# A change to a kernel

A Trainium2 kernel in Tile. Each change is traced through the code before it is run; then its result is given, and at the end why.

## The inputs

From the reference program:

~~~python
D_MODEL = 2048
BATCH = 1
SEQ = 512
DEPTH = 2
HEAD_DIM_A = 128
N_HEADS_A = D_MODEL // (2 * HEAD_DIM_A)
WIDTH_A = N_HEADS_A * HEAD_DIM_A
CONV_K = 5
CHUNK = 64
WIDTH_B = D_MODEL // 2
S5_GROUP_CH = 16
N_GROUPS_B = WIDTH_B // S5_GROUP_CH
S5_STATE = 64
DT_MIN = 0.001
DT_MAX = 0.1
RMS_EPS = 1e-6
COL_QKV = 3 * WIDTH_A
COL_ZA = WIDTH_A
COL_BETA = 2 * N_HEADS_A
COL_ALPHA = 2 * N_HEADS_A
COL_U = WIDTH_B
COL_ZB = WIDTH_B
COL_GATES = 2 * D_MODEL
PROJ_WIDTH = COL_QKV + COL_ZA + COL_BETA + COL_ALPHA + COL_U + COL_ZB + COL_GATES
SPLIT_POINTS = list(np.cumsum([COL_QKV, COL_ZA, COL_BETA, COL_ALPHA, COL_U, COL_ZB]).tolist())
kernel_name = "hybrid_gdn_s5_bidir_encoder"
~~~

The reference program's inputs, by name, type and shape:

~~~text
x: float32 [1, 512, 2048]
ln_g: float32 [2, 2048]
w_in: float32 [2, 2048, 10272]
conv_w: float32 [2, 5, 3072]
a_log: float32 [2, 2, 8]
dt_bias: float32 [2, 2, 8]
head_norm_g: float32 [2, 128]
lam_re: float32 [2, 2, 64, 64]
lam_im: float32 [2, 2, 64, 64]
log_dt: float32 [2, 2, 64]
b_re: float32 [2, 2, 64, 64, 16]
b_im: float32 [2, 2, 64, 64, 16]
c_re: float32 [2, 2, 64, 16, 64]
c_im: float32 [2, 2, 64, 16, 64]
d_skip: float32 [2, 1024]
w_glu: float32 [2, 1024, 1024]
b_glu: float32 [2, 1024]
w_pa: float32 [2, 1024, 2048]
w_pb: float32 [2, 1024, 2048]
b_gate: float32 [2, 4096]
w_out: float32 [2, 2048, 2048]
final_g: float32 [2048]
~~~

## The kernel

This version passes the check below. Parts that the changes do not touch are left out, as marked.

~~~python
from contextlib import ExitStack, nullcontext
import numpy as np
import concourse.bass as bass
import concourse.tile as tile
from concourse import mybir
from concourse._compat import with_exitstack
F32 = mybir.dt.float32
F32R = mybir.dt.float32r
I32 = mybir.dt.int32
AF = mybir.ActivationFunctionType
ALU = mybir.AluOpType
AX = mybir.AxisListType
PSUM = bass.MemoryType.PSUM
DRAM = bass.MemoryType.DRAM
D = 2048
SEQ = 512
DEPTH = 2
KT = D // 128
NH = 8
CH = 64
NCH = SEQ // CH
EPS = 1e-6
NG = 64
T_U, T_Q, T_K, T_V, T_ZA, T_ZB, T_GA, T_GB, N_CT = 0, 8, 16, 24, 32, 40, 48, 64, 80
MAGIC = 12582912.0
PRIO = 30000
XIN = 3
RAW = 2
CLB = 4
MB = 1
KFB = 1
N_Z0 = 46
YIN = 6
FILLS = (2, 3, 4)
X0 = 12
RGB = 2
WARM = 8
START_ENGINES = {mybir.EngineType.PE, mybir.EngineType.DVE, mybir.EngineType.Activation, mybir.EngineType.SP}
START = ("x0 h0 w0,0,4 s0 p0,1 x1 h1 p0,1 s1 w1,0,8 p1,2 x2 x3 h2 p0,1 p1,1 h3 p0,1 p1,1 s2 w0,4,4 "
# ... lines 40 to 44 left out
def _bc(ap, shape):
    return ap.to_broadcast(shape)
def _split(nc, hi, lo, src):
    nc.scalar.copy(out=hi, in_=src)
    nc.vector.tensor_tensor(out=lo, in0=src, in1=hi.bitcast(F32), op=ALU.subtract)
def _rsqrt(nc, pool, out, a, tag, bufs=None):
    shape = list(a.shape)
    t = pool.tile(shape, F32, name="rt_" + tag, tag=tag, bufs=bufs)
    nc.scalar.activation(out=t, in_=a, func=AF.Sqrt)
    nc.vector.reciprocal(out=out, in_=t)
    nc.vector.tensor_tensor(out=t, in0=out, in1=out, op=ALU.mult)
    nc.vector.tensor_tensor(out=t, in0=t, in1=a, op=ALU.mult)
    nc.vector.tensor_scalar(out=t, in0=t, scalar1=-0.5, scalar2=1.5, op0=ALU.mult, op1=ALU.add)
    nc.vector.tensor_tensor(out=out, in0=out, in1=t, op=ALU.mult)
def _dense(c, w, nk, hi, lo):
    gen = _dense_steps(c, w, nk, hi, lo)
    while True:
        try:
            next(gen)
        except StopIteration as e:
            return e.value
def _weights(c, w):
    n = w.shape[1]
    with c.tc.high_priority(offset=PRIO):
        raw = c.stage.tile([128, 8, 128], F32, name="w_raw", tag="w_raw", bufs=RAW)[:, 0:n]
        c.nc.sync.dma_start(out=raw, in_=w)
        wh = c.stage.tile([128, 8, 128], F32R, name="w_hi", tag="w_hi")[:, 0:n]
        wl = c.stage.tile([128, 8, 128], F32R, name="w_lo", tag="w_lo")[:, 0:n]
        _split(c.nc, wh, wl, raw)
    return wh, wl
class _Fill:
    def __init__(self, gen):
        self.gen = gen
    def run(self, n=None):
        while n is None or n > 0:
            if next(self.gen, self) is self:
                return
            n = n and n - 1
def _steps(c, acc, nk, unit, hi, lo):
    k = 0
    while k < nk:
        wh, wl = unit(k)
        for q in range(wh.shape[1]):
            c.nc.tensor.matmul(acc, wh[:, q, :], lo(k), start=k == 0, stop=False)
            c.nc.tensor.matmul(acc, wh[:, q, :], hi(k), start=False, stop=False)
            c.nc.tensor.matmul(acc, wl[:, q, :], hi(k), start=False, stop=k == nk - 1)
            k += 1
            yield
def _dense_steps(c, w, nk, hi, lo, unit=None, pool=None):
    acc = (pool or c.psd).tile([128, SEQ], F32, name="acc", tag="acc")
    yield from _steps(c, acc, nk, unit or (lambda k: _weights(c, w[:, k:k + 8, :])), hi, lo)
    return acc
def _sum_sq(c, ps, acc, t0, n, first):
    for t in range(n):
        c.nc.tensor.matmul(ps[:, t:t + 1], acc[:, (t0 + t) * 128:(t0 + t + 1) * 128], c.ones,
                           start=first and t == 0, stop=True, skip_group_check=True)
def _rsqrt_mean(c, ps, n):
    a = c.tmp.tile([128, 4], F32, name="ss_a", tag="ss_a")[:, 0:n]
    c.nc.vector.tensor_scalar(out=a, in0=ps, scalar1=1.0 / D, scalar2=EPS, op0=ALU.mult, op1=ALU.add)
    r = c.tmp.tile([128, 4], F32, name="ss_r", tag="ss_r")[:, 0:n]
    c.nc.gpsimd.tensor_tensor(out=r, in0=a, in1=_bc(c.mhalf, [128, n]), op=ALU.pow)
    return r
def _spread(c, pb, r, n):
    for t in range(n):
        c.nc.tensor.matmul(pb[:, t * 128:(t + 1) * 128], _bc(r[:, t:t + 1], [128, 128]), c.ident, start=True, stop=True)
def _rstd(c, acc, out):
    ps = c.psq.tile([128, 4], F32, name="ps_ss", tag="psq")
    _sum_sq(c, ps, acc, 0, 4, True)
    r = _rsqrt_mean(c, ps, 4)
    pb = c.psq.tile([128, SEQ], F32, name="ps_sb", tag="psq")
    _spread(c, pb, r, 4)
    c.nc.scalar.copy(out=out, in_=pb)
def _scaled_parts(c, x, g, hi, lo):
    c.nc.scalar.activation(out=hi, in_=x, func=AF.Copy, scale=g)
    c.nc.vector.scalar_tensor_tensor(out=lo, in0=x, scalar=g, in1=hi.bitcast(F32), op0=ALU.mult, op1=ALU.subtract)
def _add_squares(c, pool, k, x, acc):
    if k == 0:
        c.nc.scalar.activation(out=acc, in_=x, func=AF.Square)
    else:
        sq = pool.tile([128, SEQ], F32, name="sq", tag="t1")
        c.nc.scalar.activation(out=sq, in_=x, func=AF.Square)
        c.nc.vector.tensor_tensor(out=acc, in0=acc, in1=sq, op=ALU.add)
def _gates(c, w, hi, lo):
    nc = c.nc
    acc = c.psd.tile([128, SEQ], F32, name="acc", tag="acc")[0:64]
    with c.tc.high_priority(offset=PRIO):
        raw = c.stage.tile([128, KT, 32], F32, name="w_raw", tag="w_raw", bufs=RAW)
        nc.sync.dma_start(out=raw, in_=w)
        ws = c.stage.tile([128, KT, 64], F32R, name="w_hi", tag="w_hi")
# ... lines 134 to 137 left out
    with c.tc.high_priority(offset=PRIO):
        s = c.tmp.tile([128, SEQ], F32, name="ba", tag="t2")[0:64]
        nc.vector.tensor_tensor(out=s, in0=acc, in1=c.rstd[0:64], op=ALU.mult)
        ba = c.psq.tile([128, SEQ], F32, name="ps_ba", tag="psq")
        nc.tensor.matmul(ba, c.sum2, s, start=True, stop=True)
    return ba
def _rows(c, l, ba):
    nc = c.nc
    i = c.i
    with c.tc.tile_pool(name=f"rows{l}", bufs=1, side="right", reuse_waits="tile") as rp:
        A, B = slice(64, 128), slice(0, 64)
        par = rp.tile([128, 2], F32, name="dt_par")
        chmask = rp.tile([128, SEQ], F32, name="chmask")
        c.q.dma_start(out=chmask, in_=i["chmask"])
        c.q.dma_start(out=par, in_=i["dt_par"][l])
        beta = rp.tile([64, SEQ], F32, name="beta")
        nc.scalar.activation(out=beta, in_=ba[B], func=AF.Sigmoid)
        for d in range(2):
            c.q.dma_start(out=c.d_beta[l][d], in_=beta[32 * d:32 * d + 8, :])
        nega = rp.tile([128, 1], F32, name="nega")
        nc.scalar.activation(out=nega[A], in_=par[A, 1:2], func=AF.Exp)
        nc.vector.tensor_scalar(out=nega[A], in0=nega[A], scalar1=-1.0, scalar2=None, op0=ALU.mult)
        x = rp.tile([128, SEQ], F32, name="sp_x")
        nc.vector.tensor_scalar(out=x[A], in0=ba[A], scalar1=par[A, 0:1], scalar2=None, op0=ALU.add)
        e = rp.tile([128, SEQ], F32, name="sp_e")
        nc.scalar.activation(out=e[A], in_=x[A], func=AF.Abs)
        nc.scalar.activation(out=e[A], in_=e[A], func=AF.Exp, scale=-1.0)
        s = rp.tile([128, SEQ], F32, name="sp_s")
        nc.vector.tensor_scalar(out=s[A], in0=e[A], scalar1=2.0, scalar2=None, op0=ALU.add)
        nc.vector.reciprocal(out=s[A], in_=s[A])
        nc.vector.tensor_tensor(out=s[A], in0=s[A], in1=e[A], op=ALU.mult)
        s2 = e
        nc.vector.tensor_tensor(out=s2[A], in0=s[A], in1=s[A], op=ALU.mult)
        p = rp.tile([128, SEQ], F32, name="sp_p")
        nc.vector.tensor_scalar(out=p[A], in0=s2[A], scalar1=2.0 / 17, scalar2=None, op0=ALU.mult)
        for m in (15, 13, 11, 9, 7, 5, 3):
            nc.vector.scalar_tensor_tensor(out=p[A], in0=p[A], scalar=2.0 / m, in1=s2[A], op0=ALU.add, op1=ALU.mult)
        nc.vector.scalar_tensor_tensor(out=p[A], in0=p[A], scalar=2.0, in1=s[A], op0=ALU.add, op1=ALU.mult)
        nc.vector.scalar_tensor_tensor(out=p[A], in0=x[A], scalar=0.0, in1=p[A], op0=ALU.max, op1=ALU.add)
        R = rp.tile([128, SEQ], F32, name="r_tr")
        nc.vector.tensor_scalar(out=R[A], in0=p[A], scalar1=nega[A], scalar2=None, op0=ALU.mult)
        gc = x
        nc.vector.tensor_tensor_scan(out=gc[64:96, :], data0=chmask[64:96, :], data1=R[64:96, :], initial=0.0,
                                     op0=ALU.mult, op1=ALU.add)
        nc.vector.tensor_tensor_scan(out=gc[96:128, ::-1], data0=chmask[96:128, :], data1=R[96:128, ::-1],
                                     initial=0.0, op0=ALU.mult, op1=ALU.add)
        eg = s
        nc.scalar.activation(out=eg[A], in_=gc[A], func=AF.Exp)
        nc.scalar.copy(out=c.egr[B], in_=eg[A])
        nc.vector.tensor_tensor(out=c.egr[A], in0=eg[A], in1=c.egr[B].bitcast(F32), op=ALU.subtract)
        gv = gc.rearrange("p (n c) -> p n c", c=CH)
        dv = e.rearrange("p (n c) -> p n c", c=CH)
        for lo_, at in ((64, CH - 1), (96, 0)):
            S = slice(lo_, lo_ + 32)
            nc.vector.tensor_tensor(out=dv[S], in0=_bc(gv[S, :, at:at + 1], [32, NCH, CH]), in1=gv[S], op=ALU.subtract)
        nc.scalar.activation(out=R[B], in_=e[A], func=AF.Exp)
        ps = c.psq.tile([128, SEQ], F32, name="ps_rt", tag="psq")
        for t in range(4):
            nc.tensor.transpose(ps[:, t * 128:(t + 1) * 128], R[:, t * 128:(t + 1) * 128], c.ident)
        nc.vector.tensor_copy(out=c.gtok.rearrange("p t r -> p (t r)"), in_=ps)
        g = c.gtok[:, :, 64:128].rearrange("p t (d r) -> p t d r", d=2)[:, :, :, 0:8]
        gp = [c.gpart[:, q].rearrange("p t (d r) -> p t d r", d=2) for q in range(2)]
        for d in range(2):
            nc.scalar.copy(out=c.gph[:, :, d], in_=g[:, :, d])
            nc.vector.tensor_copy(out=gp[0][:, :, d], in_=c.gph[:, :, d].bitcast(F32))
            nc.vector.tensor_tensor(out=gp[1][:, :, d], in0=g[:, :, d], in1=gp[0][:, :, d], op=ALU.subtract)
def _halves(c, out, w, x, start, stop):
    for r in (slice(0, 64), slice(64, 128)):
        c.nc.tensor.matmul(out[r], w[:, r], x, start=start, stop=stop)
def _exp_poly(nc, pool, out, x, tag):
    shape = list(x.shape)
    n = pool.tile(shape, F32, name=f"ex_n{tag}", tag="ex_n")
    r = pool.tile(shape, F32, name=f"ex_r{tag}", tag="ex_r")
    p = pool.tile(shape, F32, name=f"ex_p{tag}", tag="ex_p")
    V = nc.vector
# ... lines 213 to 225 left out
def _sincos(nc, pool, s_out, c_out, x, tag):
    shape = list(x.shape)
    V = nc.vector
    mk = lambda nm: pool.tile(shape, F32, name=f"{nm}{tag}", tag=nm)
# ... lines 230 to 247 left out
    cq, sq = n, r2
# ... lines 249 to 260 left out
def _s5_tables(c, l):
    nc, tc, i = c.nc, c.tc, c.i
    V = nc.vector
    LOH, HIH = slice(0, 64), slice(64, 128)
    with tc.tile_pool(name=f"s5t_{l}", bufs=1, reuse_waits="tile") as pp, \
            tc.tile_pool(name=f"pst_{l}", bufs=1, space=PSUM, reuse_waits="tile") as pst:
        lam = pp.tile([128, 3, 64], F32, name="lam_in")
        b_in = pp.tile([128, 2, 128, 16], F32, name="b_in")
# ... lines 269 to 272 left out
        mk = lambda nm: pp.tile([128, 64], F32, name=nm)
        re, im, ld = lam[:, 0], lam[:, 1], lam[:, 2]
        dt, t0, t1, mag = mk("p_dt"), mk("p_t0"), mk("p_t1"), mk("p_mag")
        w = pp.tile([128, 4, 2, 64], F32, name="p_w")
# ... lines 277 to 300 left out
        ps = pst.tile([128, 4, 128], F32, name="ps_w")
        for k in range(4):
            nc.tensor.transpose(ps[:, k], w[:, k].rearrange("g r p -> g (r p)"), c.ident)
        lr = pp.tile([128, 9, 128], F32, name="lam_r")
        lq = pp.tile([128, 9, 128], F32, name="lam_q")
        f = pp.tile([128, 2, 128], F32, name="p_f")
        V.memset(lr[:, 0], 1.0)
        V.memset(lq[:, 0], 0.0)
        nc.scalar.copy(out=lr[:, 1], in_=ps[:, 0])
        nc.scalar.copy(out=lq[:, 1], in_=ps[:, 1])
        nc.scalar.copy(out=f, in_=ps[:, 2:4])
        p0 = pp.tile([128, 4, 128], F32, name="p_w0")
        p1 = pp.tile([128, 4, 128], F32, name="p_w1")
# ... lines 314 to 323 left out
        te = pp.tile([128, 2, 8, 128], F32, name="lam_e")
        to = pp.tile([128, 2, 9, 128], F32, name="lam_o")
        l8 = pp.tile([128, 3, 2, 2, NG], F32, name="lam_8")
# ... lines 327 to 351 left out
def _s5(ctx, c, l):
    nc, tc, i = c.nc, c.tc, c.i
    V = nc.vector
    HG = NG // 2
    _s5_tables(c, l)
    pss = ctx.enter_context(tc.tile_pool(name=f"pss{l}", bufs=3, space=PSUM, reuse_waits="tile"))
    LOH, HIH = slice(0, 64), slice(64, 128)
    for hf in range(2):
        with ExitStack() as es:
            sp = es.enter_context(tc.tile_pool(name=f"s5_{l}_{hf}", bufs=1, reuse_waits="tile"))
            H = sp.tile([128, 2, HG, 65], F32, name="h_st")
            lo_ = sp.tile([128, 2, 9, 64], F32, name="lam_o")
            bp = sp.tile([128, 65, 16], F32, name="b_bar")
            l8 = sp.tile([128, 3, 2, 2, HG], F32, name="lam_8")
            es2 = ExitStack()
            wk = es2.enter_context(tc.tile_pool(name=f"s5e_{l}_{hf}", bufs=2, reuse_waits="tile"))
            le = wk.tile([128, 2, 8, 64], F32, name="lam_e", bufs=1)
            bs = wk.tile([128, 64, 16], F32, name="b_swap", bufs=1)
# ... lines 370 to 379 left out
            def gen(out, a, b, lam, cs, kn):
                W = [128, 8, kn, 16]
                t = wk.tile([128, 8, 9, 16], F32, name="g_t", tag="g_t", bufs=1)[:, :, 0:kn, :]
                p, q = [lam[:, z, :, cs].rearrange("p k g -> p g k").unsqueeze(3) for z in range(2)]
                V.tensor_tensor(out=out, in0=_bc(a.unsqueeze(2), W), in1=_bc(p, W), op=ALU.mult)
                V.tensor_tensor(out=t, in0=_bc(b.unsqueeze(2), W), in1=_bc(q, W), op=ALU.mult)
                V.tensor_tensor(out=out, in0=out, in1=t, op=ALU.add)
            def load_u(j):
                u = wk.tile([128, 8, 64], F32, name="u_ch", tag="u_ch")
                c.q.dma_start(out=u.rearrange("p g n -> p (g n)"),
                              in_=c.d_u[l][j].rearrange("s (c g) n -> (s c) (g n)", g=8))
                return u
            h0 = H[:, 0, 0, 0:1]
            for q in range(8):
# ... lines 394 to 397 left out
                E = wk.tile([128, 8, 8, 16], F32, name="e_m", tag="e_m")
                gen(E, bp[:, cs], bs[:, cs], le, cs, 8)
                et = wk.tile([128, 2, 4, 128], F32, name="e_t", tag="e_t")
                pt = [pss.tile([128, 4, 128], F32, name="ps_et", tag="ps") for _ in range(2)]
# ... lines 402 to 406 left out
                pe = pss.tile([128, 2, 4, 64], F32, name="ps_e", tag="ps")
# ... lines 408 to 414 left out
            wk = es.enter_context(tc.tile_pool(name=f"s5o_{l}_{hf}", bufs=2, reuse_waits="tile"))
            def advance(out, x, lam, a, b):
                lr_, li_ = lam
                V.tensor_tensor(out=a, in0=lr_, in1=x, op=ALU.mult)
                V.tensor_tensor(out=b[LOH], in0=li_[HIH], in1=x[HIH], op=ALU.mult)
                V.tensor_tensor(out=b[HIH], in0=li_[LOH], in1=x[LOH], op=ALU.mult)
                V.tensor_tensor(out=a, in0=a, in1=b, op=ALU.add)
                V.tensor_tensor(out=out, in0=out, in1=a, op=ALU.add)
            def both(n):
                base = H[:, 0, 0, n:n + 1]
                return bass.AP(tensor=base.tensor, offset=base.offset,
                               ap=[list(base.ap[0]), [HG * 65 + 64 - 2 * n, 2], [65, HG]])
            def many(first, k, step, count):
                m = {8: 0, 16: 1}[k]
                for d in range(2):
                    for g0 in range(0, HG, 16):
                        gs = slice(g0, g0 + 16)
                        at = lambda n: H[:, d, gs, n:n + (count - 1) * step + 1:step] if d == 0 else \
                            H[:, d, gs, 64 - n - (count - 1) * step:65 - n:step]
                        t = wk.tile([128, 2, 576], F32, name="st_m", tag="g_t", bufs=1)
                        W = [128, 16, count]
                        a, b = [t[:, z, 0:16 * count].rearrange("p (g n) -> p g n", g=16) for z in range(2)]
                        advance(at(first), at(first - k // 8), [_bc(l8[:, m, z, d, gs].unsqueeze(2), W) for z in range(2)], a, b)
            many(2, 8, 2, 31)
            many(4, 16, 4, 15)
            for n in range(4, 60, 4):
                t = wk.tile([128, 2, 2, HG], F32, name="st_t", tag="g_t", bufs=1)
# ... lines 442 to 445 left out
            def kernels(jl):
                j = hf * 4 + jl
                u = load_u(j)
                ci = wk.tile([128, 2, 2, 8, 16], F32, name="c_in", tag="c_in", bufs=1)
                c.q.dma_start(out=ci, in_=i["s5_c"][l, j])
                nc.scalar.mul(out=ci[HIH], in_=ci[HIH], mul=-1.0)
                kf = wk.tile([128, 2, 15, 16], F32, name="k_f", tag="k_f", bufs=KFB)
                V.tensor_tensor(out=kf[:, :, 7], in0=_bc(c.eye16.unsqueeze(1), [128, 2, 16]),
                                in1=_bc(c.dsk[:, j * 2:j * 2 + 2].unsqueeze(2), [128, 2, 16]), op=ALU.mult)
                C = []
                pk = pss.tile([128, 2, 2, 8, 16], F32, name="ps_k", tag="ps")
                for q in range(2):
                    cs = slice(jl * 16 + q * 8, jl * 16 + q * 8 + 8)
                    cm = wk.tile([128, 8, 9, 16], F32, name=f"c_l{q}", tag="c_l", bufs=CLB)
                    gen(cm, ci[:, 0, q], ci[:, 1, q], lo_, cs, 9)
                    C.append(cm)
                    for d in range(2):
                        for g in range(4):
                            at = cs.start + 4 * d + g
                            nc.tensor.matmul(pk[32 * g:32 * g + 32, d, q], bp[:, at:at + 2].rearrange("p g c -> p (g c)"),
                                             cm[:, 4 * d + g, d:d + 8, :], start=True, stop=True)
                nc.scalar.copy(out=kf[:, :, 8:15], in_=pk[:, 0, :, 1:8])
                nc.scalar.copy(out=kf[:, :, 0:7], in_=pk[:, 1, :, 0:7])
                V.tensor_tensor(out=kf[:, :, 7], in0=kf[:, :, 7], in1=pk[:, 0, :, 0], op=ALU.add)
                V.tensor_tensor(out=kf[:, :, 7], in0=kf[:, :, 7], in1=pk[:, 1, :, 7], op=ALU.add)
                c.q.dma_start(out=c.d_k[l][j].rearrange("q g c k -> (g c) q k"), in_=kf.rearrange("p q k c -> p q (k c)"))
                M = wk.tile([128, 8, 8, 16], F32, name="m_l", tag="m_l", bufs=MB)
                for s_ in range(8):
                    c.q.dma_start(out=M[s_ * 16:(s_ + 1) * 16].rearrange("p g t c -> p g (t c)"),
                                  in_=c.d_k[l][j][:, :, 0:16, (7 - s_) * 16:(15 - s_) * 16].rearrange("q g c k -> c (q g) k"))
                return u, C, M
            def outputs(jl, u, C, M):
                j = hf * 4 + jl
                py = pss.tile([128, 8, 64], F32, name="ps_y", tag="ps")
                for g in range(8):
                    gg, q, gq = jl * 8 + g, g // 4, g % 4
                    _halves(c, py[:, g, :], C[q][:, gq, 1:9, :].rearrange("p t c -> p (t c)"), H[:, 0, gg, 0:64], True, False)
                    _halves(c, py[:, g, :], C[q][:, 4 + gq, 0:8, :].rearrange("p t c -> p (t c)"), H[:, 1, gg, 1:65], False, False)
                    _halves(c, py[:, g, :], M[:, g].rearrange("p t c -> p (t c)"), u[:, g, :], False, True)
                ys = wk.tile([128, 8, 64], F32, name="y_s", tag="y_s", bufs=1)
                nc.scalar.activation(out=ys, in_=py, func=AF.Gelu_apprx_tanh)
                c.q.dma_start(out=c.d_y[l][j].rearrange("t c g n -> (t c) (g n)"), in_=ys.rearrange("p g n -> p (g n)"))
            ready = [kernels(0)]
            for jl in range(4):
                if jl < 3:
                    ready.append(kernels(jl + 1))
                outputs(jl, *ready[jl])
def _conv_silu(c, acc, cw):
    nc = c.nc
    pre = c.tmp.tile([128, SEQ], F32, name="cv_pre", tag="t0")
    nc.vector.tensor_tensor(out=pre, in0=acc, in1=c.rstd, op=ALU.mult)
    y = c.tmp.tile([128, SEQ], F32, name="cv_y", tag="t1")
    nc.scalar.activation(out=y, in_=pre, func=AF.Copy, scale=cw[:, 2:3])
    for tap, (o0, o1, i0) in {0: (2, 512, 0), 1: (1, 512, 0), 3: (0, 511, 1), 4: (0, 510, 2)}.items():
        nc.vector.scalar_tensor_tensor(out=y[:, o0:o1], in0=pre[:, i0:i0 + o1 - o0], scalar=cw[:, tap:tap + 1],
                                       in1=y[:, o0:o1], op0=ALU.mult, op1=ALU.add)
    nc.scalar.activation(out=pre, in_=y, func=AF.Silu)
    return pre
def _qk_norms(c, ss):
    nc = c.nc
    sr = c.tmp.tile([128, 128], F32, name="qk_s", tag="qk_s", bufs=1)
    nc.vector.tensor_copy(out=sr, in_=ss)
    ps = c.psq.tile([128, 4, 32], F32, name="ps_qt", tag="psq")
    nc.tensor.transpose(ps.rearrange("p t r -> p (t r)"), sr, c.ident)
    a = c.tmp.tile([128, 4, 16], F32, name="qk_a", tag="qk_a", bufs=1)
    nc.vector.tensor_scalar(out=a, in0=ps[:, :, 0:16], scalar1=EPS, scalar2=None, op0=ALU.add)
    rs = c.tmp.tile([128, 4, 16], F32, name="qk_rs", tag="qk_rs", bufs=1)
    _rsqrt(nc, c.tmp, rs, a, "qk_t", bufs=1)
    nc.vector.tensor_scalar(out=c.rq, in0=rs[:, :, 8:16], scalar1=128.0 ** -0.5, scalar2=None, op0=ALU.mult)
    pt = c.psq.tile([8, SEQ], F32, name="ps_rk", tag="psq")
    for t in range(4):
        nc.tensor.transpose(pt[:, t * 128:(t + 1) * 128], rs[:, t, 0:8], c.ident)
    nc.scalar.copy(out=c.rsr[0:8], in_=pt)
    nc.vector.tensor_tensor(out=c.rsr[64:72], in0=pt, in1=c.rsr[0:8].bitcast(F32), op=ALU.subtract)
def _qkv(c, l, hi, lo):
    nc, tc = c.nc, c.tc
    w = c.i["w_in"]
    ss = c.psq.tile([128, 128], F32, name="ps_qk", tag="psq")
    order = [(kind, h) for h in range(NH) for kind in (1, 0)] + [(2, h) for h in range(NH)]
    for kind, h in order:
        if (kind, h) == (2, 0):
            _qk_norms(c, ss)
        ct = (T_Q, T_K, T_V)[kind] + h
        acc = _dense(c, w[l, ct], KT, hi, lo)
        with tc.high_priority(offset=3 * PRIO):
            y = _conv_silu(c, acc, c.cw[:, kind * 8 + h, :])
            if kind == 2:
                pt = c.psq.tile([128, 4, 128], F32, name="ps_v", tag="psq")
                for t in range(4):
                    nc.tensor.transpose(pt[:, t, :], y[:, t * 128:(t + 1) * 128], c.ident)
                vt = c.tmp.tile([128, 4, 128], F32, name="v_t", tag="t1")
                nc.scalar.copy(out=vt, in_=pt)
                c.q.dma_start(out=c.d_v[l][:, :, h, :].rearrange("t p d -> p t d"), in_=vt)
            else:
                row = h if kind == 1 else 8 + h
                c.q.dma_start(out=c.d_qk[l][h, :, 1 - kind, :], in_=y)
                sq = c.tmp.tile([128, SEQ], F32, name="qk_sq", tag="t2")
                nc.scalar.activation(out=sq, in_=y, func=AF.Square)
                for t in range(4):
                    nc.tensor.matmul(ss[32 * t:32 * t + 32], c.onecol[:, 31 - row:63 - row], sq[:, t * 128:(t + 1) * 128],
                                     start=(kind, h) == order[0], stop=(kind, h) == order[15], skip_group_check=True)
def _delta_pre(c, l):
    nc, tc = c.nc, c.tc
    V = nc.vector
    W = [128, 2, 4, CH]
    W4 = [128, 4, CH]
    with tc.tile_pool(name=f"dp_{l}", bufs=1, side="right", reuse_waits="tile") as wk, \
            tc.tile_pool(name=f"pp_{l}", bufs=1, space=PSUM, side="right", reuse_waits="tile") as pp:
        def store(out, x):
            if h % 4 < 2:
                c.q.dma_start(out=out, in_=x)
            else:
                c.q.dma_start(out=out[64:128], in_=x[0:64])
                c.q.dma_start(out=out[0:64], in_=x[64:128])
        for h in range(NH):
            ps = c.psq.tile(W, F32, name="ps_d", tag="psq")
            for d in range(2):
                tri = (c.mask_f, c.mask_b)[d]
                for q in range(2):
                    rg = wk.tile(W4, F32R, name="r_g", tag="r_g", bufs=RGB)
                    V.tensor_tensor(out=rg, in0=_bc(tri.unsqueeze(1), W4), in1=_bc(c.gpart[:, q, :, 8 * d + h:8 * d + h + 1], W4), op=ALU.mult)
                    nc.tensor.matmul(ps[:, d], c.strict[d], rg, start=q == 0, stop=q == 1)
            ev = wk.tile(W, F32, name="e_v", tag="o_t", bufs=2)
# ... lines 569 to 572 left out
            kq = wk.tile([128, 2, SEQ], F32, name="k_q")
            c.q.dma_start(out=kq, in_=c.d_qk[l][h])
            pb = c.psq.tile([128, SEQ], F32, name="ps_b", tag="psq")
            nc.tensor.matmul(pb, _bc(c.selr[:, h:h + 1], [128, 128]), c.rsr, start=True, stop=True)
            V.tensor_tensor(out=kq[:, 0, :], in0=kq[:, 0, :], in1=pb, op=ALU.mult)
            for d in range(2):
                pe = c.psq.tile([128, SEQ], F32, name="ps_eg", tag="psq")
                r = 32 * d + h
                nc.tensor.matmul(pe, _bc(c.selr[:, r:r + 1], [128, 128]), c.egr, start=True, stop=True)
                ke = wk.tile([128, 4, 4, CH], F32, name="k_e")
                pv = pe.rearrange("p (t a c) -> p t a c", t=4, a=2)
                kv = kq.rearrange("p z (t a c) -> p z t a c", t=4, a=2)
                V.tensor_tensor(out=ke[:, :, 0:4:3, :], in0=kv[:, 1], in1=pv, op=ALU.mult)
                V.tensor_tensor(out=ke[:, :, 1:3, :], in0=kv[:, 0], in1=pv, op=ALU.mult)
                last = CH - 1 if d == 0 else 0
                nc.scalar.copy(out=c.egl[:, h // 4, d if h % 4 < 2 else 1 - d, h % 4, ::1 - 2 * d], in_=pe[:, last:SEQ:CH])
                c.q.dma_start(out=c.d_keqe[l][d, :, :, h, :].rearrange("n p x -> p n x"),
                              in_=ke.rearrange("p t (a z) c -> p (t a) (z c)", a=2))
            pg = pp.tile([128, 4, 2, CH], F32, name="ps_g", tag="pp")
# ... lines 592 to 595 left out
            lt = wk.tile(W, F32, name="l_t", tag="o_t", bufs=2)
# ... lines 597 to 602 left out
            pk = pp.tile([128, 4, 128], F32, name="ps_kt", tag="pp")
            for t in range(4):
                nc.tensor.transpose(pk[:, t, :], kq[:, 0, t * 128:(t + 1) * 128], c.ident)
            for d in range(2):
                kd = wk.tile([128, 4, 128], F32, name="k_d", tag="o_t", bufs=2)
# ... lines 608 to 610 left out
def _delta_inv(c, l):
    nc, tc = c.nc, c.tc
    V = nc.vector
    with tc.tile_pool(name=f"di_{l}", bufs=1, reuse_waits="tile") as pp:
        li = pp.tile([128, CH, CH], F32, name="l_in")
        c.q.dma_start(out=li, in_=c.d_lt[l].rearrange("d h (n s) c -> (d h n) s c", s=CH))
        be = pp.tile([128, CH], F32, name="beta_i")
        c.q.dma_start(out=be, in_=c.d_beta[l].rearrange("d h (n s) -> (d h n) s", s=CH))
        nb = pp.tile([128, CH], F32, name="nbeta_i")
        V.tensor_scalar(out=nb, in0=be, scalar1=-1.0, scalar2=None, op0=ALU.mult)
        X = pp.tile([128, CH, CH], F32, name="x_inv")
        W = [64, 16, CH]
        F, B = slice(0, 64), slice(64, 128)
        for q in range(0, CH, 16):
            r = slice(q, q + 16)
            V.tensor_tensor(out=X[F, r], in0=li[F].rearrange("p s c -> p c s")[:, r], in1=_bc(nb[F, r].unsqueeze(2), W), op=ALU.mult)
            V.tensor_tensor(out=X[B, r], in0=li[B, r], in1=_bc(nb[B].unsqueeze(1), W), op=ALU.mult)
        tm = pp.tile([128, 1024], F32, name="x_tmp")
        for k in range(1, CH - 1):
            n = CH - 1 - k
            t = tm[:, 0:n * k].rearrange("p (i j) -> p i j", j=k)
            V.tensor_tensor(out=t, in0=_bc(X[:, k + 1:, k:k + 1], [128, n, k]),
                            in1=_bc(X[:, k:k + 1, 0:k], [128, n, k]), op=ALU.mult)
            V.tensor_tensor(out=X[:, k + 1:, 0:k], in0=X[:, k + 1:, 0:k], in1=t, op=ALU.add)
        V.memset(X.rearrange("p i j -> p (i j)")[:, 0:CH * CH:CH + 1], 1.0)
        o = li
        for q in range(0, CH, 16):
            r = slice(q, q + 16)
            V.tensor_tensor(out=o[F, r], in0=X[F].rearrange("p c s -> p s c")[:, r], in1=_bc(be[F, r].unsqueeze(2), W), op=ALU.mult)
            V.tensor_tensor(out=o[B, r], in0=X[B, r], in1=_bc(be[B, r].unsqueeze(2), W), op=ALU.mult)
        c.q.dma_start(out=c.d_ti[l].rearrange("d h n s c -> (d h n) s c"), in_=o)
def _delta_scan(c, l, fill):
    nc, tc = c.nc, c.tc
    V = nc.vector
    HL = [slice(0, 64), slice(64, 128)]
    H4 = 4
    with ExitStack() as es:
        psp = es.enter_context(tc.tile_pool(name=f"sps_{l}", bufs=1, space=PSUM, reuse_waits="tile"))
        tp = es.enter_context(tc.tile_pool(name=f"st_{l}", bufs=1, side="right", reuse_waits="tile"))
        wk = es.enter_context(tc.tile_pool(name=f"sw_{l}", bufs=2, side="right", reuse_waits="tile"))
        Sg = [tp.tile([128, 2, H4, 128], F32, name=f"s_st{hg}") for hg in range(2)]
        og = [tp.tile([128, 4, H4, 128], F32, name=f"o_tok{hg}") for hg in range(2)]
        steps = [(hg, j) for hg in range(2) for j in range(NCH)]
        token = {}
        def where(j):
            n_ = (j, NCH - 1 - j)
            return n_, (n_[0] // 2, n_[1] // 2), (HL[j % 2], HL[1 - j % 2])
        def load(hg, j):
# ... lines 659 to 661 left out
            T = wk.tile([128, H4, CH], F32, name="t_i", tag="t_i")
            ke = []
            for d in range(2 if j else 0):
                x = wk.tile([128, 4, 128], F32, name=f"ke_s{d}", tag=f"ke_s{d}")
                c.q.dma_start(out=x, in_=c.d_keqe[l][d, n_[d], :, hs, :])
                ke.append(x)
            if p == 0:
                for d in range(2):
                    t = t_[d]
                    v = wk.tile([128, 4, 128], F32, name=f"v_s{d}", tag=f"v_s{d}")
                    c.q.dma_start(out=v, in_=c.d_v[l][t, :, hs, :])
                    kd = wk.tile([128, 4, 128], F32, name=f"kd_s{d}", tag=f"kd_s{d}")
                    c.q.dma_start(out=kd, in_=c.d_kd[l][d, t, :, hs, :])
                    A = wk.tile([128, 4, CH], F32, name=f"a_s{d}", tag=f"a_s{d}")
# ... lines 676 to 680 left out
        def norm(hg):
            ot = og[hg]
            ms = tp.tile([128, 4, H4], F32, name=f"o_ms{hg}")
            for t in range(4):
                sq = wk.tile([128, H4, 128], F32, name="o_sq", tag=f"o_sq{t % 2}", bufs=1)
# ... lines 686 to 688 left out
            f = tp.tile([128, 4, H4], F32, name=f"o_f{hg}")
# ... lines 690 to 697 left out
            def head(h):
                pt = c.psq.tile([128, 4, 128], F32, name="ps_o", tag="psq")
                for t in range(4):
                    nc.tensor.transpose(pt[:, t, :], ot[:, t, h, :], c.ident)
                of = wk.tile([128, 4, 128], F32, name="o_t", tag=f"o_sq{h % 2}", bufs=1)
                nc.vector.tensor_scalar(out=of, in0=pt, scalar1=c.hng, scalar2=None, op0=ALU.mult)
                c.q.dma_start(out=c.d_o[l][hg * 4 + h], in_=of.rearrange("p t x -> p (t x)"))
            return [lambda h=h: head(h) for h in range(H4)]
        def lanes(x, d):
            e = x[:, d, 0:1, 0:1]
            n = x.ap[1][0]
            return bass.AP(tensor=e.tensor, offset=e.offset,
                           ap=[list(x.ap[0]), [n * (1 - 2 * d) + 256, 2], [128, 2], [1, 128]])
        late = []
        ahead = load(*steps[0])
        for s, (hg, j) in enumerate(steps):
# ... lines 714 to 719 left out
            ps = psp.tile([128, 2, H4, 128], F32, name="ps_T", tag="T")
            r = wk.tile([128, H4, 128], F32, name="r_s", tag="r_s", bufs=1)
# ... lines 722 to 736 left out
            pv = psp.tile([128, 2, H4, 128], F32, name="ps_V", tag="W")
# ... lines 738 to 742 left out
            vv = wk.tile([128, 2, 2, 128], F32, name="v_n", tag="v_n")
            nc.scalar.copy(out=vv, in_=pv[:, :, 0:2, :])
            fill.run(FILLS[1])
            if j < NCH - 1:
                pS = psp.tile([128, 2, H4, 128], F32, name="ps_S", tag="W")
# ... lines 748 to 775 left out
def _start(c, tiles, x_in, g, hi, lo, ssq):
    nc, tc = c.nc, c.tc
    xs, units = {}, {}
    with ExitStack() as es:
        xp = es.enter_context(tc.tile_pool(name="x0", bufs=4, side="right", reuse_waits="tile"))
        pp = es.enter_context(tc.tile_pool(name="ps0", bufs=3, space=PSUM, reuse_waits="tile"))
        run = [_Fill(t(j, lambda k, j=j: units[j, k], pp)) for j, (t, _) in enumerate(tiles)]
        with tc.manual_schedule(engines=START_ENGINES):
            for op in START.split():
                a = [int(v) for v in op[1:].split(",")]
                k = a[0]
                if op[0] == "x":
                    xs[k] = xp.tile([128, SEQ], F32, name="x_in", tag="x_in", bufs=X0)
# ... lines 789 to 801 left out
def _finish(c, w, hi, lo, x, ssq, xf, fin, out):
    nc, tc = c.nc, c.tc
    V = nc.vector
    m, n = KT - 1, SEQ // 2
    HS = [slice(0, n), slice(n, SEQ)]
    units = [_weights(c, w[:, u:u + 8, :]) for u in range(0, KT, 8)]
    xr = c.tmp.tile([128, SEQ], F32, name="x_res", tag="x_in", bufs=XIN)
    nc.sync.dma_start(out=xr, in_=x)
    sq = c.tmp.tile([128, SEQ], F32, name="sq", tag="t1")
    with tc.tile_pool(name="fin", bufs=1, space=PSUM, reuse_waits="tile") as fp:
        ps = [fp.tile([128, 2], F32, name=f"f_ss{q}") for q in range(2)]
        pb = [fp.tile([128, n], F32, name=f"f_sb{q}") for q in range(2)]
        acc = [c.psd.tile([128, SEQ], F32, name="acc", tag="acc")[:, 0:n] for q in range(2)]
        def product(q):
            return _steps(c, acc[q], KT, lambda k: units[k // 8], lambda k: hi(k)[:, HS[q]], lambda k: lo(k)[:, HS[q]])
        def residual(q):
            V.tensor_tensor(out=xr[:, HS[q]], in0=xr[:, HS[q]], in1=acc[q], op=ALU.add)
            nc.scalar.activation(out=sq[:, HS[q]], in_=xr[:, HS[q]], func=AF.Square)
            nc.scalar.activation(out=xf[m // 8][:, m % 8, HS[q]], in_=xr[:, HS[q]], func=AF.Copy, scale=fin[:, m:m + 1])
        def scaled(q):
            for k in range(KT // 2, 0, -1):
                z = xf[(k - 1) // 4][:, (k - 1) % 4 * 2:(k - 1) % 4 * 2 + 2, HS[q]]
                V.tensor_tensor(out=z, in0=z, in1=_bc(pb[q].unsqueeze(1), [128, 2, n]), op=ALU.mult)
                nc.sync.dma_start(out=out[2 * k - 2:2 * k, :, HS[q]].rearrange("m p n -> p m n"), in_=z)
                yield
# ... lines 827 to 850 left out
def hybrid_encoder_kernel(ctx: ExitStack, tc: tile.TileContext, i: dict, out: bass.AP, dbg=None):
# ... lines 852 to 855 left out
    V = nc.vector
    const = ctx.enter_context(tc.tile_pool(name="const", bufs=1))
    c.one = ctx.enter_context(tc.tile_pool(name="one", bufs=1))
    c.stage = ctx.enter_context(tc.tile_pool(name="stage", bufs=3))
    c.tmp = ctx.enter_context(tc.tile_pool(name="tmp", bufs=2))
    P = ctx.enter_context(tc.tile_pool(name="acts", bufs=1))
    c.psd = ctx.enter_context(tc.tile_pool(name="psd", bufs=3, space=PSUM))
    c.psq = ctx.enter_context(tc.tile_pool(name="psq", bufs=1, space=PSUM))
    c.dram = ctx.enter_context(tc.tile_pool(name="scratch", bufs=1, space=DRAM))
    dt = lambda nm, shape: [c.dram.tile(shape, F32, name=f"{nm}{l}") for l in range(DEPTH)]
# ... lines 866 to 874 left out
    c.d_v = dt("d_v", [4, 128, NH, 128])
# ... lines 876 to 886 left out
    def load(nm, shape, pool=const):
        t = pool.tile(shape, F32, name="k_" + nm, tag="t2" if pool is c.tmp else "k_" + nm)
        c.q.dma_start(out=t, in_=i[nm])
        return t
    def ptile(q):
        return P.tile([128, 8, SEQ], F32R, name=f"act{q}", tag=f"act{q}")
    one = const.tile([128, 1], F32, name="one")
    nc.vector.memset(one, 1.0)
    nc.scalar.activation(out=one, in_=one, func=AF.Square)
    c.rsr = const.tile([128, SEQ], F32R, name="rsr")
    nc.vector.memset(c.rsr.bitcast(F32), 0.0)
    warm = c.psq.tile([128, SEQ], F32, name="warm", tag="psq")
    for _ in range(WARM):
        nc.tensor.matmul(warm, c.rsr[:, 0:128], c.rsr, start=True, stop=True)
    lng = [const.tile([128, KT], F32, name=f"lng{l}") for l in range(DEPTH)]
# ... lines 902 to 904 left out
    hi = lambda k: xg[k // 8][:, k % 8, :]
    lo = lambda k: xg[2 + k // 8][:, k % 8, :]
    ssq = c.one.tile([128, SEQ], F32, name="ssq", tag="ssq")
    c.ones = const.tile([128, 1], F32, name="ones")
    nc.vector.memset(c.ones, 1.0)
    c.onecol = const.tile([128, 64], F32, name="onecol")
    nc.vector.memset(c.onecol, 0.0)
    nc.vector.memset(c.onecol[:, 31:32], 1.0)
    c.mhalf = const.tile([128, 1], F32, name="mhalf")
    nc.vector.memset(c.mhalf, -0.5)
    c.ident = load("ident", [128, 128])
# ... lines 916 to 918 left out
    for nm in ("str_f", "str_b"):
        t = load(nm, [128, 128], c.tmp)
        c.strict.append(const.tile([128, 128], F32R, name="r_" + nm))
        nc.vector.tensor_copy(out=c.strict[-1], in_=t)
    c.eye16 = load("eye16", [128, 16])
    c.sum2 = load("sum2", [64, 128])
    sel = load("sel", [128, 64], c.tmp)
    c.selr = const.tile([128, 64], F32R, name="selr")
    nc.vector.tensor_copy(out=c.selr, in_=sel)
    fin = load("final_g", [128, KT])
    c.egr = const.tile([128, SEQ], F32R, name="egr")
    c.rstd = const.tile([128, SEQ], F32, name="rstd_b")
    c.gtok = const.tile([128, 4, 128], F32, name="gtok")
    c.gph = const.tile([128, 4, 2, 8], F32R, name="gph")
    c.gpart = const.tile([128, 2, 4, 16], F32, name="gpart")
    c.egl = const.tile([128, 2, 2, 4, NCH], F32, name="egl")
    c.rq = const.tile([128, 4, NH], F32, name="rq")
    for l in range(DEPTH):
        w = i["w_in"]
        def u_tile(j, unit=None, pool=None):
            acc = yield from _dense_steps(c, w[l, T_U + j], KT, hi, lo, unit, pool)
            with tc.high_priority(offset=PRIO):
                u = c.tmp.tile([128, 8, 64], F32, name="u_t", tag="t0")
                V.tensor_tensor(out=u, in0=acc.rearrange("p (n s) -> p s n", s=8),
                                in1=c.rstd.rearrange("p (n s) -> p s n", s=8), op=ALU.mult)
                c.q.dma_start(out=c.d_u[l][j].rearrange("s p n -> p s n"), in_=u)
        n_u = 0
        if l == 0:
            _start(c, [(u_tile, w[l, T_U + j]) for j in range(3)], i["x"], lng[0], hi, lo, ssq)
            n_u = 3
        else:
            _rstd(c, ssq, c.rstd)
        par = c.one.tile([128, 24 * 5], F32, name="cw")
        nc.sync.dma_start(out=par, in_=i["conv_w"][l])
        c.cw = par.rearrange("p (t k) -> p t k", k=5)
        chp = c.one.tile([128, 41], F32, name="chp")
        nc.sync.dma_start(out=chp, in_=i["ch_par"][l])
        bglu, bgate, c.hng = chp[:, 0:8], chp[:, 8:40], chp[:, 40:41]
        c.dsk = c.one.tile([128, 16], F32, name="dsk")
        nc.sync.dma_start(out=c.dsk, in_=i["d_skip"][l])
        for j in range(n_u, 8):
            _Fill(u_tile(j)).run()
        ba = _gates(c, i["w_ba"][l], hi, lo)
        _rows(c, l, ba)
        with tc.high_priority(offset=2 * PRIO):
            _s5(c, l)
        _qkv(c, l, hi, lo)
        _delta_pre(c, l)
        _delta_inv(c, l)
        def z_tile(j):
            acc = yield from _dense_steps(c, w[l, T_ZA + j], KT, hi, lo)
            with tc.high_priority(offset=PRIO):
                z = c.tmp.tile([128, SEQ], F32, name="z_t", tag="t0")
                V.tensor_tensor(out=z, in0=acc, in1=c.rstd, op=ALU.mult)
                if j < 16:
                    nc.scalar.activation(out=z, in_=z, func=AF.Silu)
                    nc.sync.dma_start(out=(c.d_za if j < 8 else c.d_zb)[l][j % 8], in_=z)
                else:
                    nc.scalar.activation(out=z, in_=z, func=AF.Sigmoid, bias=bgate[:, j - 16:j - 15])
                    nc.sync.dma_start(out=c.d_g[l][j - 16], in_=z)
        ys = []
        def load_y(pool, tag, bufs, q, j):
            y = pool.tile([128, SEQ], F32, name="ys_in", tag=tag, bufs=bufs)
            q.dma_start(out=y.rearrange("p (t n) -> p t n", t=8), in_=c.d_y[l][j].rearrange("t c g n -> (c g) t n"))
            return y
        def state_branch():
            yh, bh, yl, bl = [ptile(q) for q in range(4)]
            for j in range(8):
                y = ys[j] if j < YIN else load_y(c.tmp, "x_in", XIN, nc.sync, j)
                with tc.high_priority(offset=PRIO):
                    _split(nc, yh[:, j, :], yl[:, j, :], y)
            for j in range(8):
                acc = yield from _dense_steps(c, i["w_glu"][l, j], 8, lambda k: yh[:, k, :], lambda k: yl[:, k, :])
                with tc.high_priority(offset=PRIO):
                    y = c.tmp.tile([128, 8, 64], F32, name="ys_in", tag="x_in", bufs=XIN)
                    nc.sync.dma_start(out=y, in_=c.d_y[l][j].rearrange("t c g n -> (c g) t n"))
                    z = c.tmp.tile([128, SEQ], F32, name="z_in", tag="t2")
                    nc.sync.dma_start(out=z, in_=c.d_zb[l][j])
                    s = c.tmp.tile([128, SEQ], F32, name="glu_s", tag="t0")
                    nc.scalar.activation(out=s, in_=acc, func=AF.Sigmoid, bias=bglu[:, j:j + 1])
                    V.tensor_tensor(out=s, in0=s, in1=y.rearrange("p t n -> p (t n)"), op=ALU.mult)
                    V.tensor_tensor(out=z.rearrange("p (n t) -> p t n", t=8), in0=z.rearrange("p (n t) -> p t n", t=8),
                                    in1=s.rearrange("p (t n) -> p t n", t=8), op=ALU.mult)
                    _split(nc, bh[:, j, :], bl[:, j, :], z)
            for m in range(KT):
                acc = yield from _dense_steps(c, i["w_pb"][l, m], 8, lambda k: bh[:, k, :], lambda k: bl[:, k, :])
                with tc.high_priority(offset=PRIO):
                    gb = c.tmp.tile([128, SEQ], F32, name="g_in2", tag="t2")
                    nc.sync.dma_start(out=gb, in_=c.d_g[l][16 + m])
                    V.tensor_tensor(out=gb, in0=acc, in1=gb, op=ALU.mult)
                    nc.sync.dma_start(out=c.d_m[l][m], in_=gb)
        def filler():
            ys.extend(load_y(yp, "ys", YIN, c.q, j) for j in range(YIN))
            for j in range(N_Z0, 48):
                yield from z_tile(j)
            yield from state_branch()
        for j in range(N_Z0):
            _Fill(z_tile(j)).run()
        with tc.tile_pool(name=f"yin_{l}", bufs=1, reuse_waits="tile") as yp, \
# ... lines 1018 to 1021 left out
        with tc.tile_pool(name=f"end_{l}", bufs=1, reuse_waits="tile") as ep:
            mh = [ep.tile([128, 8, SEQ], F32R, name=f"m_h{q}") for q in range(2)]
            ml = [ep.tile([128, 8, SEQ], F32R, name=f"m_l{q}") for q in range(2)]
            ah, al = ptile(0), ptile(2)
            with tc.tile_pool(name=f"ain_{l}", bufs=3, side="right", reuse_waits="tile") as ip:
                for h in range(8):
                    o = ip.tile([128, SEQ], F32, name="o_in", tag="o_in")
                    nc.sync.dma_start(out=o, in_=c.d_o[l][h])
                    z = ip.tile([128, SEQ], F32, name="z_in", tag="z_in")
                    nc.sync.dma_start(out=z, in_=c.d_za[l][h])
                    with tc.high_priority(offset=PRIO):
                        V.tensor_tensor(out=o, in0=o, in1=z, op=ALU.mult)
                        _split(nc, ah[:, h, :], al[:, h, :], o)
            for m in range(KT):
                acc = _dense(c, i["w_pa"][l, m], 8, lambda k: ah[:, k, :], lambda k: al[:, k, :])
                with tc.high_priority(offset=PRIO):
                    ga = c.tmp.tile([128, SEQ], F32, name="g_in", tag="t2")
                    nc.sync.dma_start(out=ga, in_=c.d_g[l][m])
                    gb = c.tmp.tile([128, SEQ], F32, name="m_in", tag="x_in", bufs=XIN)
# ... lines 1041 to 1045 left out
            if not last:
                xg = [ptile(q) for q in range(4)]
            else:
                xf = [ptile(q).bitcast(F32) for q in range(2)]
            ssq = c.one.tile([128, SEQ], F32, name="ssq", tag="ssq")
            mhi = lambda k: mh[k // 8][:, k % 8, :]
            mlo = lambda k: ml[k // 8][:, k % 8, :]
            for m in range(KT - last):
                acc = _dense(c, i["w_out"][l, m], KT, mhi, mlo)
                with tc.high_priority(offset=PRIO):
                    xr = c.tmp.tile([128, SEQ], F32, name="x_res", tag="x_in", bufs=XIN)
                    nc.sync.dma_start(out=xr, in_=(i["x"] if l == 0 else d_x[l - 1])[m])
                    V.tensor_tensor(out=xr, in0=xr, in1=acc, op=ALU.add)
                    if not last:
                        nc.sync.dma_start(out=d_x[l][m], in_=xr)
                        _scaled_parts(c, xr, lng[l + 1][:, m:m + 1], xg[m // 8][:, m % 8, :], xg[2 + m // 8][:, m % 8, :])
                        _add_squares(c, c.tmp, m, xr, ssq)
                    else:
                        sq = ssq if m == 0 else c.tmp.tile([128, SEQ], F32, name="sq", tag="t1")
# ... lines 1065 to 1072 left out
def _layout(inp):
    f = {k: np.asarray(v) for k, v in inp.items()}
    A = np.ascontiguousarray
    L = DEPTH
    o = {}
    def tiles(w):
        l, k, n = w.shape
        return w.reshape(l, k // 128, 128, n // 128, 128).transpose(0, 3, 2, 1, 4)
# ... lines 1081 to 1134 left out
    o["eye16"] = np.tile(np.eye(32, 16, dtype=np.float32), (4, 1))
# ... lines 1136 to 1143 left out
def kernel(**inputs):
# ... lines 1145 to 1148 left out
    ins = {k[3:-5]: nc.dram_tensor(k, v.shape, mybir.dt.from_np(v.dtype), kind="ExternalInput").ap()
           for k, v in arrays.items()}
    out = nc.dram_tensor("out_0_dram", (KT, 128, SEQ), F32, kind="ExternalOutput").ap()
# ... lines 1152 to 1157 left out
~~~

## The check

Each version is built for the chip and then run in the instruction-level simulator with its race detector on. The run must end, and the outputs must be finite and agree with the reference within bounds. A version can fail by a data race, a semaphore race, a deadlock, NaN or inf, wrong values, a read of memory that it has not written, or a refusal by the build. The simulator fills memory that was never written with NaN and refuses most reads of bytes that still belong to an earlier tile. Tile gives a tile its slot at its first write; tiles of one tag take their slots in the order in which the code first writes them, while other ready work may be reordered; a deadlock over slots is found when the kernel is built.

## Change 1, to the kernel above

~~~diff
--- before.py
+++ after.py
@@ -505,6 +505,7 @@
     nc = c.nc
     sr = c.tmp.tile([128, 128], F32, name="qk_s", tag="qk_s", bufs=1)
     nc.vector.tensor_copy(out=sr, in_=ss)
+    yield
     ps = c.psq.tile([128, 4, 32], F32, name="ps_qt", tag="psq")
     nc.tensor.transpose(ps.rearrange("p t r -> p (t r)"), sr, c.ident)
     a = c.tmp.tile([128, 4, 16], F32, name="qk_a", tag="qk_a", bufs=1)
@@ -512,6 +513,7 @@
     rs = c.tmp.tile([128, 4, 16], F32, name="qk_rs", tag="qk_rs", bufs=1)
     _rsqrt(nc, c.tmp, rs, a, "qk_t", bufs=1)
     nc.vector.tensor_scalar(out=c.rq, in0=rs[:, :, 8:16], scalar1=128.0 ** -0.5, scalar2=None, op0=ALU.mult)
+    yield
     pt = c.psq.tile([8, SEQ], F32, name="ps_rk", tag="psq")
     for t in range(4):
         nc.tensor.transpose(pt[:, t * 128:(t + 1) * 128], rs[:, t, 0:8], c.ident)
@@ -522,28 +524,43 @@
     w = c.i["w_in"]
     ss = c.psq.tile([128, 128], F32, name="ps_qk", tag="psq")
     order = [(kind, h) for h in range(NH) for kind in (1, 0)] + [(2, h) for h in range(NH)]
+    squares, values = [], []
+    norms = None
+    def sums(kind, h, sq):
+        row = h if kind == 1 else 8 + h
+        for t in range(4):
+            nc.tensor.matmul(ss[32 * t:32 * t + 32], c.onecol[:, 31 - row:63 - row], sq[:, t * 128:(t + 1) * 128],
+                             start=(kind, h) == order[0], stop=(kind, h) == order[15], skip_group_check=True)
+    def tokens(h, y):
+        pt = c.psq.tile([128, 4, 128], F32, name="ps_v", tag="psq")
+        for t in range(4):
+            nc.tensor.transpose(pt[:, t, :], y[:, t * 128:(t + 1) * 128], c.ident)
+        with tc.high_priority(offset=3 * PRIO):
+            vt = c.tmp.tile([128, 4, 128], F32, name="v_t", tag="t1")
+            nc.scalar.copy(out=vt, in_=pt)
+            c.q.dma_start(out=c.d_v[l][:, :, h, :].rearrange("t p d -> p t d"), in_=vt)
     for kind, h in order:
-        if (kind, h) == (2, 0):
-            _qk_norms(c, ss)
         ct = (T_Q, T_K, T_V)[kind] + h
         acc = _dense(c, w[l, ct], KT, hi, lo)
+        if len(squares) == 2:
+            for a in squares:
+                sums(*a)
+            squares = []
+        if values:
+            tokens(*values.pop())
+        if kind == 2:
+            norms = norms or _qk_norms(c, ss)
+            next(norms, None)
         with tc.high_priority(offset=3 * PRIO):
             y = _conv_silu(c, acc, c.cw[:, kind * 8 + h, :])
             if kind == 2:
-                pt = c.psq.tile([128, 4, 128], F32, name="ps_v", tag="psq")
-                for t in range(4):
-                    nc.tensor.transpose(pt[:, t, :], y[:, t * 128:(t + 1) * 128], c.ident)
-                vt = c.tmp.tile([128, 4, 128], F32, name="v_t", tag="t1")
-                nc.scalar.copy(out=vt, in_=pt)
-                c.q.dma_start(out=c.d_v[l][:, :, h, :].rearrange("t p d -> p t d"), in_=vt)
+                values.append((h, y))
             else:
-                row = h if kind == 1 else 8 + h
                 c.q.dma_start(out=c.d_qk[l][h, :, 1 - kind, :], in_=y)
                 sq = c.tmp.tile([128, SEQ], F32, name="qk_sq", tag="t2")
                 nc.scalar.activation(out=sq, in_=y, func=AF.Square)
-                for t in range(4):
-                    nc.tensor.matmul(ss[32 * t:32 * t + 32], c.onecol[:, 31 - row:63 - row], sq[:, t * 128:(t + 1) * 128],
-                                     start=(kind, h) == order[0], stop=(kind, h) == order[15], skip_group_check=True)
+                squares.append((kind, h, sq))
+    return lambda: tokens(*values.pop())
 def _delta_pre(c, l):
     nc, tc = c.nc, c.tc
     V = nc.vector
@@ -962,7 +979,7 @@
         _rows(c, l, ba)
         with tc.high_priority(offset=2 * PRIO):
             _s5(c, l)
-        _qkv(c, l, hi, lo)
+        last_v = _qkv(c, l, hi, lo)
         _delta_pre(c, l)
         _delta_inv(c, l)
         def z_tile(j):
@@ -1014,6 +1031,8 @@
             yield from state_branch()
         for j in range(N_Z0):
             _Fill(z_tile(j)).run()
+            if j == 0:
+                last_v()
         with tc.tile_pool(name=f"yin_{l}", bufs=1, reuse_waits="tile") as yp, \
                 tc.manual_schedule(engines={mybir.EngineType.PE}):
             fill = _Fill(filler())
~~~

### Trace

1. The diff, hunk by hunk.
 - `_qk_norms` gains two `yield`s: one after `sr` is copied from `ss`, one after `c.rq`. It touches tags qk_s, qk_a, qk_rs, qk_t and psq.
 - `_qkv` gains the lists `squares` and `values`, the generator handle `norms`, and the helpers `sums` (matmuls into `ss`, psq bank) and `tokens` (`ps_v` in psq, `v_t` in t1, DMA to `c.d_v`).
 - The loop issues `sums` in pairs after a later dense product, `tokens` one trip late, and one `norms` segment per V trip.
 - `_qkv` returns a lambda for the last V head. The layer body stores it as `last_v` and calls it after `z_tile(0)`.

2. The generator. Does each segment run, and exactly once? `norms = norms or _qk_norms(c, ss)` creates it at trip 16, (2,0), and `next(norms, None)` runs it to the first yield. Trip 17 runs up to `c.rq`. Trip 18 runs the transposes into `ps_rk` and both writes of `c.rsr`, then ends; the default swallows the StopIteration. For trips 19 to 23 the exhausted generator is still truthy, so none is created again and `next` gives None. All three segments run before `_qkv` returns.

3. The count of squares. `order` has 16 q/k entries, then 8 V entries. Trip 0 leaves length 1 and trip 1 leaves 2. Trip 2 emits sums for items 0 and 1, empties the list and then appends item 2. Trip 3 makes it 2 again. Trip 8 emits items 6 and 7. Trip 14 emits 12 and 13; trips 14 and 15 append their own. Trip 16 finds length 2 and emits 14 and 15, and the lines for this stand above `norms = norms or ...`. All 16 rows are therefore in `ss` before `nc.vector.tensor_copy(out=sr, in_=ss)`.

4. Accumulation flags. `sums` takes its own `kind, h` as parameters, so `start=(kind, h) == order[0]` is evaluated for the item and not for the current trip. Item 0 is (1,0): four starting matmuls, one per range 0-31, 32-63, 64-95 and 96-127. On trn2 the Trainium skill's PSUM page states that a starting matmul clears bits over the bank times the quadrants written, so the four do not disturb each other. Items 1 to 15 accumulate over the same 32 x 128 regions, and (0,7) carries stop. Rows are 0-7 for kind 1 and 8-15 for kind 0, as before. Each item rewrites the same region, so the tracked write order keeps item 0 first even at the lower priority.

5. Slots of t2. `qk_sq` comes from `c.tmp`, two buffers. Could the third square need a slot that the list still holds? At trip 2, sq0 and sq1 occupy both. `sums` for both is written before `sq = c.tmp.tile(...)` of trip 2, so their last reads precede the third first write. At trip 15 the live pair is sq14 and sq15; both are read at trip 16, and V trips allocate no t2. The held pair fits exactly.

6. The single psq slot, the tightest resource: `psq` has bufs=1. `ss` is requested at the top but first written at trip 2, and read last by the copy to `sr` in trip 16. Would another psq tile be first written between? `tokens` needs `values`, which is empty until the end of trip 16; the first call is trip 17. From there the sequence is `ps_v`(0), `ps_qt`, `ps_v`(1), `ps_rk`, `ps_v`(2), and so on to `ps_v`(6) at trip 23. `ps_v`(0) is drained by `nc.scalar.copy(out=vt, in_=pt)` inside the same `tokens` call; `ps_qt` is last read by the `a` computation in its own segment; `ps_rk` is read by the two writes of `c.rsr`. No two lives overlap in code order, so one slot suffices. The yields fall at points where no psq tile of the generator is live.

7. The SBUF values carried across yields. `sr` crosses the first yield and `rs` the second; both have private tags with bufs=1 and one tile per layer. `tokens` and `_conv_silu` use t0 and t1 only. Nothing overwrites them. `rs` is fully written by `_rsqrt` before `rs[:, t, 0:8]` is transposed.

8. Held V outputs in t0. `_conv_silu` returns `pre`, tag t0, two slots. At trip 17, y0 is held while the dense product runs; `tokens(0, y0)` is emitted and then `cv_pre` for head 1 takes a slot. At most one held y and one new one exist. `v_t` and `cv_y` share t1: `v_t` is written and stored to `d_v` before the next `cv_y` in code, and `cv_y` dies at the Silu. Two slots cover both.

9. The last head. After trip 23 `values` holds (7, y7). It stays live through `_delta_pre`, `_delta_inv` and `z_tile(0)`. `z_tile(0)` writes `z_t`, tag t0: y7 has one slot, and y6's slot was freed by `tokens(6, ...)` at trip 23, so z takes it. `last_v()` then reads y7; `z_tile(1)` comes after. In `_delta_pre` the printed tiles come from `wk`, `pp` and psq, not t0; lines 569 to 572, 592 to 595, 597 to 602 and 608 to 610 are left out and are not guessed at. A circular wait would need a tile whose release lies after a further t0 claim with both slots held; the printed lines give no such point, since z0 is released by its own store.

10. psq at `last_v`. The printed psq tiles of `_delta_pre` (`ps_d`, `ps_b`, `ps_eg`) come earlier in code; `_delta_inv` uses none, and `z_tile` accumulates in `psd`. `ps_v`(7) claims the slot afterwards and is drained by the copy to `v_t`. The call precedes `tc.manual_schedule(engines={mybir.EngineType.PE})`, so it does not enter the hand order.

11. Who needs the delayed data? `c.d_v[l]` is read in `_delta_scan` by `in_=c.d_v[l][t, :, hs, :]`, head 7 included. N_Z0 is 46, so j = 0 occurs and `last_v()` emits the store before the scan code. The tile is a per-layer DRAM pool tile, so the load is ordered on the store. `c.rsr` is read in `_delta_pre`, after trip 18. `c.rq` has its writer at trip 17, inside `_qkv`. `c.d_qk` stores keep their place.

12. Names and operands. `values` is never rebound, so the lambda and the main loop see one list; `squares` is rebound only in `_qkv`, and no helper reads it. `tokens` pops a (h, y) pair matching its parameters. Operands, shapes and engines are those of the removed lines. Trip 23 pops head 6 before head 7 is appended, so exactly one entry remains for `last_v`.

13. Priority. The matmuls and `ps_v` transposes drop to base priority. Could PE work ahead of them starve a slot for ever? Each tag is claimed in code order, and steps 5 to 10 show code order itself runs with the slots available, so the oldest pending instruction can always go on. This affects time only.

14. Weighing. No fault was found. The riskiest new access is the transpose of y7 after `z_tile(0)`; it is closed by `c.tmp` having two t0 slots and by `if j == 0: last_v()` standing before the second z tile and the scan. What remains uncertain is the left-out lines of `_delta_pre`. The forecast is that the version passes.

Verdict before the run: it passes the check (chance of passing: 92 in 100).

### Result

The version passed the check.

## Why change 1 passed

A near version produced NaN or inf:

~~~text
NonfiniteError: d_v0_96 has 16384 nan elements, 25%
~~~

From that version to this one:

~~~diff
--- before.py
+++ after.py
@@ -1032,4 +1032,6 @@
         for j in range(N_Z0):
             _Fill(z_tile(j)).run()
+            if j == 0:
+                last_v()
         with tc.tile_pool(name=f"yin_{l}", bufs=1, reuse_waits="tile") as yp, \
                 tc.manual_schedule(engines={mybir.EngineType.PE}):
~~~

The change delays each V head's transpose and store by one trip, so head 7 is still in `values` when `_qkv` ends, and its store exists only if the returned lambda is called. `if j == 0: last_v()` calls it after `z_tile(0)`, before `_delta_scan` loads `in_=c.d_v[l][t, :, hs, :]`. That store then precedes the load in code order.

The near version lacks just these two lines, and its message fits. One scan load fills `[128, 4, 128]`, 65536 elements over four heads. One head is 128 x 128 = 16384, exactly the reported 25%. That head's part of `d_v` was never written, and the simulator fills such memory with NaN.

The deciding rule comes from the code: a deferred store must be issued before its reader. The message confirms the count.

The slots hold too. Between `y` of head 7 and `last_v()`, the only printed claim on tag t0 is `z_t` of `z_tile(0)`. `c.tmp` has `bufs=2`, and the older slot was already released by `tokens` for head 6. With `bufs=1` on `psq`, `ps_v` claims the bank only after the printed `psq` tiles of `_delta_pre`.

The trace in hindsight. The forecast was right. Step 11 decided it: `last_v()` puts head 7's store ahead of the scan's read of `d_v`. Steps 9 and 10 add the t0 and psq slots. Recounted: 16 q/k entries, pairs emitted up to trip 16, norms segments at trips 16, 17 and 18, seven `tokens` calls inside `_qkv` for heads 0 to 6, one left over. Steps 9 and 10 leaned on the printed part of `_delta_pre`; the pass settles in the simulator the doubt about its left-out lines and about the lower priority in step 13. It settles nothing about a chip, which was not run.

To carry over. When a loop is changed to issue each trip's store one trip late, count the item left after the last trip and find the call that flushes it before the first reader. Then check that every claim on the same tag in between finds another slot while its own is held.
